# A change to a kernel

A Trainium2 kernel in raw Bass. Each change is traced through the code before it is run; then its result is given, and at the end why.

## The inputs

From the reference program:

~~~python
D_MODEL = 1024
BATCH = 1
SEQ = 512
DEPTH = 2
DEC_BATCH = 1
DEC_SEQ = 64
PAST_LEN = 128
CHUNK = 64
N_PAR_LAYERS = (DEPTH + 1) // 2
N_GM_LAYERS = DEPTH // 2
POOL_WINDOWS = (2, 4, 8, 16)
POOL_GROUPS = 4
POOL_GROUP_DIM = D_MODEL // 8
POOL_WIDTH = POOL_GROUPS * POOL_GROUP_DIM
POOL_STATE = max(POOL_WINDOWS) - 1
N_HEADS = 8
HEAD_DIM = D_MODEL // 16
N_KV_HEADS = 4
Q_PER_KV = N_HEADS // N_KV_HEADS
ATT_WIDTH = N_HEADS * HEAD_DIM
N_IDX_HEADS = 8
IDX_DIM = 64
TOPK_MAX = 256
Q_BLOCK = 128
ROPE_THETA = 500000.0
MIX_WIDTH = POOL_WIDTH + ATT_WIDTH
GM_CHUNK = 128
GM_HALF = D_MODEL
GM_GROUPS = 8
GM_GROUP_DIM = GM_HALF // GM_GROUPS
N_EXPERT_GROUPS = 4
EXPERTS_PER_GROUP = 8
N_EXPERTS = N_EXPERT_GROUPS * EXPERTS_PER_GROUP
TOPK_IN_GROUP = 2
D_EXPERT = D_MODEL // 4
MOE_BLOCK = 128
RMS_EPS = 1e-6
LN_EPS = 1e-5
kernel_name = "hybrid_pool_dsa_gmlp_hmoe_stream_step"
~~~

The reference program's inputs, by name, type and shape:

~~~text
x_prompt: float32 [1, 512, 1024]
x_sample: float32 [1, 64, 1024]
cache_k: float32 [1, 1, 128, 4, 64]
cache_v: float32 [1, 1, 128, 4, 64]
cache_idx_k: float32 [1, 1, 128, 64]
state_pool: float32 [1, 1, 15, 512]
norm_mix: float32 [2, 1024]
norm_ffn: float32 [2, 1024]
norm_final: float32 [1024]
par_w_in: float32 [1, 1024, 2120]
par_pool_w: float32 [1, 4, 128, 128]
par_pool_scale: float32 [1, 512]
par_w_out: float32 [1, 1024, 1024]
gm_w_in: float32 [1, 1024, 2048]
gm_ln_g: float32 [1, 1024]
gm_ln_b: float32 [1, 1024]
gm_ws: float32 [1, 8, 128, 128]
gm_bs: float32 [1, 8, 128]
gm_w_out: float32 [1, 1024, 1024]
moe_router_group: float32 [2, 1024, 4]
moe_router_expert: float32 [2, 1024, 32]
moe_w_gate: float32 [2, 32, 1024, 256]
moe_w_up: float32 [2, 32, 1024, 256]
moe_w_down: float32 [2, 32, 256, 1024]
~~~

## The kernel

This version passes the check below. Parts that the changes do not touch are left out, as marked.

~~~python
from contextlib import ExitStack
import numpy as np
import concourse.bass as bass
from concourse import mybir
F32 = mybir.dt.float32
BF16 = mybir.dt.bfloat16
I32 = mybir.dt.int32
U32 = mybir.dt.uint32
ALU = mybir.AluOpType
ACT = mybir.ActivationFunctionType
AX = mybir.AxisListType
P = 128
D = 1024
C = D // P
TP, TS = 512, 64
T = TP + TS
PAST = 128
ROWS = [P] * (TP // P) + [TS]
T0 = [P * j for j in range(len(ROWS))]
NT = len(ROWS)
PW_ = 512
# ... lines 22 to 28 left out
NE, EG, NGRP = 32, 8, 4
FE = 256
BLK = 64
PAIRS = NE * BLK // P
MAIN = NE * BLK
NOV = 18
NPB = PAIRS + NOV // 2
OOB = 1 << 15
# ... lines 37 to 44 left out
CON = {}
# ... lines 46 to 52 left out
def constants():
    con = np.zeros((P, NCON), np.float32)
    def put(name, a):
        lo, hi = CON[name]
# ... lines 57 to 80 left out
def build(nc, a, out):
    es = ExitStack()
    with es:
        sb = lambda name, shape, dt=F32: es.enter_context(nc.sbuf_tensor(name, shape, dt))
        sem = lambda name: es.enter_context(nc.semaphore(name))
        ps = [es.enter_context(nc.psum_tensor(f"bank{i}", [P, 512], F32)) for i in range(8)]
        dram = lambda name, shape, dt=F32: nc.dram_tensor(name, shape, dt, kind="Internal").ap()
        h_rows = [dram(f"h_rows{l}", [T, D]) for l in range(2)]
        y_rows = [dram(f"y_rows{l}", [2 * T, D]) for l in range(2)]
        x = sb("x", [P, NT, D])
        hT = sb("hT", [P, C, T])
        ring = sb("ring", [P, 24576])
        mid = sb("mid", [P, 7168])
        dw = sb("dw", [P, 2, C, 512])
# ... lines 95 to 103 left out
        tab = sb("tab", [P, NPB, 2], I32)
        m8 = sb("m8", [P, 8])
        gates = sb("gates", [P, NT, 2])
        gix = sb("gix", [P, 2, 2], I32)
        six = sb("six", [P, 2, 2], I32)
        ovf = sb("ovf", [P, NOV + 2], I32)
        def c_(name, n=None):
            lo, hi = CON[name]
# ... lines 112 to 119 left out
        qiT = cut(ring, 4 * T).rearrange("p (a t) -> p a t", a=4)
        kiT = cut(ring, TP)
        kiTs = cut(ring, PAST + TS)
        rl = cut(ring, 1024).rearrange("p (a n) -> p a n", a=2)
        pool_out = rl.rearrange("p a n -> p (a n)").rearrange("p (a n) -> p a n", a=2)
        sm = cut(ring, 1024).rearrange("p (a n) -> p a n", a=2)
        pr = cut(ring, 1024).rearrange("p (a n) -> p a n", a=2)
        pT = cut(ring, 1024).rearrange("p (a n) -> p a n", a=2)
        kdc = pT.rearrange("p a n -> p (a n)")[:, 0:640].rearrange("p (a n) -> p a n", a=5)
        kd = cut(ring, 1024).rearrange("p (b a n) -> p b a n", b=2, a=4)
        at[0] = 8192
        R = cut(ring, NT * QKV).rearrange("p (j n) -> p j n", j=NT)
        qT = cut(ring, 4 * T).rearrange("p (a t) -> p a t", a=4)
        kT = cut(ring, NKV * TP).rearrange("p (a t) -> p a t", a=NKV)
        kTs = cut(ring, NKV * (PAST + TS)).rearrange("p (a t) -> p a t", a=NKV)
        index = cut(ring, NT * TP).rearrange("p (j n) -> p j n", j=NT)
        vc = cut(ring, 256)
        kic = cut(ring, 64)
# ... lines 138 to 143 stand in the diff
        lng, lnb = ring[:, 21504:22528], ring[:, 22528:23552]
        wsm = ring[:, 23552:24576].rearrange("p (g n) -> p g n", g=8)
        hr = mid[:, 0:2048].rearrange("p (b n) -> p b n", b=2)
        junk = mid[:, 6144:7168]
        ckr = mid[:, 2048:2304]
        dT = mid[:, 0:4 * T].rearrange("p (g t) -> p g t", g=NG)
        line = mid[:, 2304:2304 + NG * LINE].rearrange("p (g t) -> p g t", g=NG)
        ta, tb = mid[:, 4728:4728 + LINE], mid[:, 4728 + LINE:4728 + 2 * LINE]
        rt = mid[:, 6144:6528].rearrange("p (a n) -> p a n", a=4)
        pw = mid[:, 6528:7040].rearrange("p (g n) -> p g n", g=NG)
        sp15 = sb("sp15", [HIST, 512])
        xg = hr
        xT = mid[:, 2048:4096].rearrange("p (b c n) -> p b c n", b=2, c=C)
# ... lines 157 to 163 stand in the diff
        def rcut(n, k=None):
            w = rq[:, rat[0]:rat[0] + n]
            rat[0] += n
# ... lines 167 to 172 left out
        lem = rcut(NT * NE, NT)
# ... lines 174 to 176 left out
        oh = [rcut(NT * NE, NT) for _ in range(2)]
        mbf = rcut(NT * NE // 2).bitcast(BF16).rearrange("p (j n) -> p j n", j=NT)
        cnt = rcut(NE)
        cnti = rcut(NE).bitcast(I32)
# ... lines 181 to 199 left out
        s_dw, s_dwf = [sem(f"dense_loaded{b}") for b in range(2)], sem("dense_used")
# ... lines 201 to 205 left out
        s_res = sem("residual_added")
# ... lines 207 to 220 left out
        s_tab, s_tabc = sem("slots_inverted"), sem("slot_tab_written")
        s_kvo, s_poo, s_gvo, s_out = sem("kv_out"), sem("pool_state_out"), sem("gm_v_out"), sem("y_out")
        s_wst, s_wsm, s_gps, s_gev = sem("ws_turned"), sem("ws_masked"), sem("gm_in_done"), sem("gelu_done")
# ... lines 224 to 230 stand in the diff
        s_xt, s_xte, s_gud = sem("x_turned"), sem("xT_copied"), sem("gate_up_done")
# ... lines 232 to 241 stand in the diff
        tasks = [("turn", 0)]
        tasks += [("proj", q, j) for q in (0, 1) for j in range(NT)]
        tasks += [("proj", 2, 0)] + [("turn", 1 + j) for j in range(NT)]
# ... lines 245 to 255 left out
        def _(sp):
            def dense(q):
                if q >= 2:
                    sp.wait_ge(s_dwf, q - 1)
                if q < 4:
                    lo = PW_ + order(q)
                    src = a["par_w_in"][0, :, lo:lo + QC].rearrange("(p c) n -> p c n", c=C)
                elif q == 4:
                    src = a["par_w_in"][0, :, 0:PW_].rearrange("(p c) n -> p c n", c=C)
                elif q < 7:
                    src = a["par_w_out"][0, :, (q - 5) * 512:(q - 4) * 512].rearrange("(c p) n -> p c n", c=C)
                elif q < 11:
                    lo = [1024, 1536, 0, 512][q - 7]
                    src = a["gm_w_in"][0, :, lo:lo + 512].rearrange("(p c) n -> p c n", c=C)
                else:
                    src = a["gm_w_out"][0, :, (q - 11) * 512:(q - 10) * 512].rearrange("(p c) n -> p c n", c=C)
                sp.dma_start(dw[:, q % 2, :, 0:src.shape[2]], src).then_inc(s_dw[q % 2], 16)
# ... lines 273 to 276 left out
                sp.dma_start(gain[:, :], src.partition_broadcast(P)).then_inc(s_gain, 16)
            def load_router(l):
                if l:
# ... lines 280 to 332 stand in the diff
            for j in range(1, 4):
                sp.dma_start(x[:, j, :], a["x_prompt"][0, P * j:P * j + P, :]).then_inc(s_xl[j], 16)
            sp.dma_start(x[0:TS, 4, :], a["x_sample"][0]).then_inc(s_xl[4], 16)
# ... lines 336 to 339 left out
            dense(0)
            dense(1)
# ... lines 342 to 347 left out
            for q in range(2, 7):
                dense(q)
            sp.wait_ge(s_rope, 2 * NT)
            for o, lo, w in ((2, OK_, 256), (3, OV, 256), (4, OKI, 64)):
                dst = out[o][0, 0] if o == 4 else out[o][0, 0].rearrange("t h d -> t (h d)")
                sp.dma_start(dst.rearrange("(j p) n -> p j n", p=P), R[:, 0:4, lo:lo + w]).then_inc(s_kvo, 16)
                dst = out[o + 4][0, 0] if o == 4 else out[o + 4][0, 0].rearrange("t h d -> t (h d)")
                sp.dma_start(dst, R[0:TS, 4, lo:lo + w]).then_inc(s_kvo, 16)
            sp.wait_ge(s_poe, 1)
            for k in range(2):
                sp.dma_start(out[5 + 4 * k][0, 0], pool_out[0:HIST, k, :]).then_inc(s_poo, 16)
            sp.wait_ge(s_kvo, 16 * 6)
# ... lines 360 to 369 stand in the diff
            combine(0)
            for b in range(2):
                sp.dma_start(*((lng, a["gm_ln_g"][0].partition_broadcast(P)) if b else
# ... lines 373 to 381 stand in the diff
            sp.wait_ge(s_ln, NT)
            sp.dma_start(out[10][0, 0], v[0:TS, 4, :]).then_inc(s_gvo, 16)
            dense(11)
# ... lines 385 to 391 stand in the diff
            combine(1)
            for j in range(NT):
                sp.wait_ge(s_h, 4 * NT + j + 1)
                dst = out[0][0, T0[j]:T0[j] + P, :] if j < 4 else out[1][0]
                sp.dma_start(dst, hr[0:ROWS[j], j % 2, :]).then_inc(s_hst[j % 2], 16)
# ... lines 397 to 400 left out
        def _(pool):
            done = [0]
            def link(ins):
                done[0] += 1
                ins.then_inc(s_pc, 1)
                pool.wait_ge(s_pc, done[0])
# ... lines 407 to 415 left out
            for g in range(NG):
                src, w = line[:, g, :], 1
                for i in range(g + 1):
                    dst = (ta, tb)[i % 2]
# ... lines 420 to 422 left out
                dst = (ta, tb)[(g + 1) % 2]
# ... lines 424 to 428 left out
            def carry(signal, to, before):
                pool.wait_ge(signal, before)
                pool.tensor_tensor(cell[:, to:to + 1], cell[:, 4:5], cell[:, 5:6], ALU.add).then_inc(signal, 1)
            def take_index(dst, l, i, n):
                pool.tensor_copy(dst, tab[:, bass.ds(i, 1), :].rearrange("p a v -> p (a v)")).then_inc(s_cry[l], 1)
                carry(s_cry[l], 2 * l, 2 * n + 1)
            def gather(l, i, b, n, turned=None):
                if turned is not None:
                    pool.wait_ge(s_xt, turned + PAIRS * l)
# ... lines 438 to 440 left out
            def scatter(l, i, b, n):
                pool.wait_ge(s_yea, i + 1 + PAIRS * l)
                pool.wait_ge(s_yed, i + 1 + PAIRS * l)
                take_index(six[:, b, :], l, i, n)
                pool.indirect_dma_start(y_rows[l], bass.IndirectOffsetOnAxis(ap=six[:, b, 1:2], axis=0), yb[:, b, :], None,
                                        bounds_check=2 * T - 1, oob_is_err=False).then_inc(s_sc[l][b], 16)
            for l in range(2):
                pool.wait_ge(s_tabc, l + 1)
# ... lines 449 to 455 left out
                    scatter(l, i, b, 2 * i + 3)
                with pool.Fori(0, PAIRS // 2 - 1) as r:
                    step(2 * r, 0)
# ... lines 459 to 483 stand in the diff
            def copy(dst, src):
                return act.activation(dst, src, ACT.Copy)
            def norm(n):
                def square(j):
                    if n == 0:
                        act.wait_ge(s_xl[j], 16)
                    else:
                        act.wait_ge(s_res, [0, 10, 15, 25, 30][n] - NT + j + 1)
                    act.activation(junk[0:ROWS[j], :], x[0:ROWS[j], j, :], ACT.Square, scale=D ** -0.5,
                                   accum_out=st[0:ROWS[j], j:j + 1]).then_inc(s_ssq, 1)
                    act.wait_ge(s_ssq, NT * n + j + 1)
                    act.activation(st[0:ROWS[j], 5 + j:6 + j], st[0:ROWS[j], j:j + 1], ACT.Sqrt, bias=eps[0:ROWS[j], 0:1]).then_inc(s_rs, 1)
                def hT_copy(j):
                    act.wait_ge(s_tp, NT * n + j + 1)
                    for k in range(2):
                        ins = copy(hT[:, 4 * k:4 * k + 4, T0[j]:T0[j] + ROWS[j]],
                                   ps[2 * (j % 2) + k][:, :].rearrange("p (c t) -> p c t", c=4)[:, :, 0:ROWS[j]])
                    ins.then_inc(s_ht, 1)
                square(0)
                for j in range(NT):
                    if j + 1 < NT:
                        square(j + 1)
                    if n < 4:
                        hT_copy(j)
            act.wait_ge(s_eps, 2)
            norm(0)
            for task in tasks:
# ... lines 511 to 525 left out
                elif task[0] == "turn":
# ... lines 527 to 534 left out
                    elif i < 6:
                        j = i - 1
                        copy(qiT[:, :, T0[j]:T0[j] + ROWS[j]], b0[:, :, 0:ROWS[j]])
                        dst = kiT[:, T0[j]:T0[j] + P] if j < 4 else kiTs[:, PAST:PAST + TS]
                        copy(dst, b1[:, 0, 0:ROWS[j]]).then_inc(s_te, 1)
                    else:
                        j = i - 6
                        copy(qT[:, :, T0[j]:T0[j] + ROWS[j]], b0[:, :, 0:ROWS[j]])
                        dst = kT[:, :, T0[j]:T0[j] + P] if j < 4 else kTs[:, :, PAST:PAST + TS]
                        copy(dst, b1[:, :, 0:ROWS[j]]).then_inc(s_te, 1)
# ... lines 545 to 560 left out
            def probsT(u):
# ... lines 562 to 565 left out
                src, dst = (z.rearrange("p (c n) -> p c n", c=4) for z in (ps[u % 2][:, :], pT[:, u % 2, :]))
                if b < 4:
                    copy(dst[:, 0:b + 1, :], src[:, 0:b + 1, :]).then_inc(s_pte, 1)
                else:
                    copy(dst[:, 0, 0:TS], src[:, 0, 0:TS])
                    copy(dst[0:TS, 1, 0:TS], src[0:TS, 1, 0:TS]).then_inc(s_pte, 1)
            def heads(k):
                b, g = k // NKV, k % NKV
                act.wait_ge(s_pv, 2 * k + 2)
                copy(hT[:, 4 + g, T0[b]:T0[b] + ROWS[b]], ps[4 + k % 2][:, 0:ROWS[b]]).then_inc(s_oe, 1)
# ... lines 576 to 593 left out
            def experts(l):
# ... lines 595 to 597 left out
                def turned(i, b, first=False):
                    act.wait_ge(s_xt, i + 1 + PAIRS * l)
                    if not first:
                        act.wait_ge(s_gud, i - 1 + PAIRS * l)
# ... lines 602 to 604 left out
                def rest(i, b, g, first=False, last=False):
                    act.wait_ge(s_gud, i + 1 + PAIRS * l)
                    if not (first and b == 0):
                        act.wait_ge(s_hh, i + PAIRS * l)
                    act.activation(sg, ps[2 + b][:, 0:FE], ACT.Silu).then_inc(s_sg, 1)
                    if not (last and b == 1):
                        turned(i + 1, 1 - b, first and b == 0)
                    act.wait_ge(s_dd, i + 1 + PAIRS * l)
                    if not first:
                        act.wait_ge(s_sc[l][b], 16 * g)
# ... lines 615 to 625 left out
                with act.If(npairs > 0):
                    with act.Fori(0, npairs) as m:
                        act.wait_ge(o_t[l], m + 1)
                        for k in range(2):
                            ins = copy(xT[:, 0, 4 * k:4 * k + 4, :], ps[k][:, :].rearrange("p (c t) -> p c t", c=4))
                        ins.then_inc(o_te[l], 1)
                        act.wait_ge(o_gu[l], m + 1)
                        act.activation(sg, ps[2][:, 0:FE], ACT.Silu).then_inc(o_sg[l], 1)
# ... lines 634 to 671 left out
            norm(3)
            experts(1)
            norm(4)
        @block.vector
        def _(dve):
            done = [0]
            def link(ins):
                done[0] += 1
                ins.then_inc(s_dc, 1)
                dve.wait_ge(s_dc, done[0])
            def inverse_root(r, square, root, e, dst):
                link(dve.reciprocal(dst, root))
                link(dve.scalar_tensor_tensor(st[0:r, 60:61], square, e, dst, ALU.add, ALU.mult))
# ... lines 685 to 694 stand in the diff
                        if n < 4:
                            dve.wait_ge(s_tp, NT * n + j - 1)
                        if n in (1, 3, 4):
                            before = {1: 0, 3: 1, 4: 2}[n] * (3 - j % 2) + j // 2
                            dve.wait_ge(s_hst[j % 2], 16 * before)
                    dve.scalar_tensor_tensor(hr[0:r, j % 2, :], x[0:r, j, :], st[0:r, 14 + j:15 + j], gain[0:r, :],
                                             ALU.mult, ALU.mult).then_inc(s_h, 1)
            def rope(j, lo, nh, dup, dst_n):
                r = ROWS[j]
                hv = R[0:r, j, lo:lo + nh * HD].rearrange("p (h d) -> p h d", h=nh)
# ... lines 705 to 708 left out
                dve.tensor_tensor(t[0], x1, co, ALU.mult)
                dve.tensor_tensor(t[1], x2, si, ALU.mult)
                dve.tensor_tensor(t[2], x2, co, ALU.mult)
# ... lines 712 to 731 left out
            def index_add(b):
                r, n = ROWS[b], nkeys(b)
                acc = index[0:r, b, 0:n]
                for h in range(NIH):
# ... lines 736 to 738 left out
                    if h == 0:
                        dve.tensor_scalar(acc, rl[0:r, u % 2, 0:n], wi, None, ALU.mult).then_inc(s_ia, 1)
                    else:
                        dve.scalar_tensor_tensor(acc, rl[0:r, u % 2, 0:n], wi, acc, ALU.mult, ALU.add).then_inc(s_ia, 1)
                    dve.wait_ge(s_ia, u + 1)
            def top_k(b):
# ... lines 745 to 751 left out
                dve.tensor_scalar(acc, acc, 0.5 * (NEG_SEL + NEG_ADM), NEG, ALU.is_gt, ALU.mult).then_inc(s_mb, 1)
# ... lines 753 to 763 left out
            def masked(u):
# ... lines 765 to 773 left out
                dve.tensor_tensor_reduce(sm[0:r, u % 2, 0:n], ps[2 + u % 2][0:r, 0:n], index[0:r, b, 0:n], 1.0, -3.0e38,
                                         ALU.add, ALU.max, st[0:r, 20 + u % 2:21 + u % 2]).then_inc(s_sm, 1)
                dve.wait_ge(s_sm, u + 1)
                dve.tensor_scalar(st[0:r, 10 + u % 2:11 + u % 2], st[0:r, 20 + u % 2:21 + u % 2], -SCALE, None,
                                  ALU.mult).then_inc(s_nm, 1)
            def normed(u):
# ... lines 780 to 783 left out
                dve.tensor_scalar(pr[0:r, u % 2, 0:n], pr[0:r, u % 2, 0:n], st[0:r, 22 + u % 2:23 + u % 2], None,
                                  ALU.mult).then_inc(s_pr, 1)
# ... lines 786 to 790 left out
            def dense_out(k):
                for n in range(2 * NT):
# ... lines 793 to 796 left out
                    dve.tensor_tensor(xs, xs, ps[4 + n % 4][0:r, :], ALU.add).then_inc(s_res, 1)
            def route(l):
# ... lines 799 to 817 left out
                dve.tensor_tensor(mbf, oh[0], oh[1], ALU.add).then_inc(s_m, 1)
# ... lines 819 to 827 left out
                link(dve.scalar_tensor_tensor(slt, pp, float(BLK), dlt.unsqueeze(1).to_broadcast([P, NT, NE]), ALU.is_ge, ALU.mult))
                link(dve.tensor_tensor(slt, slt, pp, ALU.add))
                link(dve.tensor_tensor(slt, slt, bc("base"), ALU.add))
                for k in range(2):
                    link(dve.tensor_tensor(slo, slt, oh[k], ALU.mult))
                    link(dve.tensor_reduce(slf[:, :, k:k + 1], slo, AX.X, ALU.add))
# ... lines 834 to 840 left out
                link(dve.tensor_tensor(ohh, c_("iota")[:, 0:NPB].unsqueeze(1).to_broadcast([P, 2 * NT, NPB]),
                                       slh[:, 0].unsqueeze(2).to_broadcast([P, 2 * NT, NPB]), ALU.is_equal))
                parts = c_("parts", 2).rearrange("p h (a v) -> p h a v", v=2)
                for h in range(2):
# ... lines 845 to 850 stand in the diff
                link(dve.tensor_copy(ov2[:, NOV:NOV + 1], inc[:, NE - 1:NE]))
# ... lines 852 to 860 stand in the diff
                link(dve.tensor_tensor(gdf[:, :, 0:1], gdf[:, :, 0:1], gdf[:, :, 1:2], ALU.mult))
                link(dve.reciprocal(gates[:, :, 0:1], gdf[:, :, 0:1]))
                link(dve.tensor_tensor(gates[:, :, 1:2], gates[:, :, 0:1], gsm[:, :, 1:2], ALU.mult))
            def experts(l):
                def pair(i, b, g, first=False):
                    dve.wait_ge(s_sg, i + 1 + PAIRS * l)
                    if not (first and b == 0):
                        dve.wait_ge(s_ht2, i + PAIRS * l)
                    dve.tensor_tensor(hh, sg, ps[2 + b][:, FE:2 * FE], ALU.mult).then_inc(s_hh, 1)
                    dve.wait_ge(s_ht2, i + 1 + PAIRS * l)
                    if not first:
                        dve.wait_ge(s_dd, i - 1 + PAIRS * l)
                    dve.tensor_copy(hhT[:, b], ps[4][:, 0:256].rearrange("p (c n) -> p c n", c=2)).then_inc(s_hte, 1)
                    dve.wait_ge(s_dd, i + 1 + PAIRS * l)
                    if not first:
                        dve.wait_ge(s_sc[l][b], 16 * g)
                    dve.tensor_copy(yb[:, b, 0:512], ps[6][:, :]).then_inc(s_yed, 1)
                pair(0, 0, 0, True)
                pair(1, 1, 0, True)
                with dve.Fori(1, PAIRS // 2) as r:
                    pair(2 * r, 0, r)
                    pair(2 * r + 1, 1, r)
                dve.wait_ge(s_ovf, l + 1)
                npairs = dve.value_load(ovf[0:1, NOV + 1:NOV + 2], min_val=0, max_val=NOV // 2)
                with dve.If(npairs > 0):
                    with dve.Fori(0, npairs) as m:
                        dve.wait_ge(o_sg[l], m + 1)
                        dve.tensor_tensor(hh, sg, ps[2][:, FE:2 * FE], ALU.mult).then_inc(o_h[l], 1)
                        dve.wait_ge(o_ht[l], m + 1)
                        dve.tensor_copy(hhT[:, 0], ps[4][:, 0:256].rearrange("p (c n) -> p c n", c=2)).then_inc(o_hte[l], 1)
                        dve.wait_ge(o_d[l], m + 2)
# ... lines 892 to 904 stand in the diff
            dense_out(0)
            zero_logits(0)
# ... lines 907 to 913 stand in the diff
                                        c_("tri").unsqueeze(1).to_broadcast([P, 4, P]), ALU.mult)
            ins.then_inc(s_wsm, 1)
            dve.wait_ge(s_gml, 48)
            for j in range(NT):
# ... lines 918 to 924 left out
                dve.scalar_tensor_tensor(v[0:r, j, :], v[0:r, j, :], st[0:r, 36 + 2 * j:37 + 2 * j], lng[0:r, :], ALU.subtract, ALU.mult).then_inc(s_vc, 1)
# ... lines 926 to 928 left out
                dve.scalar_tensor_tensor(v[0:r, j, :], v[0:r, j, :], st[0:r, 51 + j:52 + j], lnb[0:r, :], ALU.mult, ALU.add).then_inc(s_ln, 1)
            def mix_out(j):
# ... lines 931 to 936 left out
                for k in range(2):
                    ins = dve.tensor_tensor(v[0:r, j, k * 512:k * 512 + 512].rearrange("p (g n) -> p g n", g=4),
                                            ps[2 * (j % 2) + k][0:r, :].rearrange("p (g n) -> p g n", g=4),
                                            gbias[0:r, 4 * k:4 * k + 4].unsqueeze(2).to_broadcast([r, 4, P]), ALU.add)
                ins.then_inc(s_mxe, 1)
                dve.wait_ge(s_mxe, j + 1)
            def gate(n):
# ... lines 944 to 947 left out
                dve.tensor_tensor(vs, vs, ut[0:r, n % 2, :], ALU.mult).then_inc(s_gu, 1)
# ... lines 949 to 952 left out
                gate(3 * NT + j)
            dense_out(1)
            zero_logits(1)
# ... lines 956 to 962 stand in the diff
                return pe.transpose(dst, src, ident[0:k, 0:k])
            def norm_turn(n, j):
                r = ROWS[j]
# ... lines 966 to 968 left out
                for c in range(C):
                    ins = turn(ps[2 * (j % 2) + c // 4][:, (c % 4) * P:(c % 4) * P + r], hr[0:r, j % 2, c:D:C], r)
# ... lines 971 to 976 left out
            for task in tasks:
                if task[0] == "proj":
# ... lines 979 to 989 left out
                    if j == NT - 1:
                        pe.wait_ge(s_pps, n + 1)
                        pe.nop().then_inc(s_dwf, 1)
                elif task[0] == "pool":
# ... lines 994 to 1002 left out
                    if m == 7:
                        pe.wait_ge(s_pps, n + 1)
                        pe.nop().then_inc(s_dwf, 1)
# ... lines 1006 to 1031 left out
                else:
# ... lines 1033 to 1038 left out
                    lo = 64 * (h % 2)
                    keys = kiTs if b == 4 else kiT
                    pe.matmul(ps[2 + u % 2][0:ROWS[b], 0:nkeys(b)], qiT[lo:lo + 64, h // 2, T0[b]:T0[b] + ROWS[b]],
                              keys[lo:lo + 64, 0:nkeys(b)], start=True, stop=True).then_inc(s_is, 1)
            def scores(u):
# ... lines 1044 to 1049 left out
                lo, g = 64 * (h % 2), h // 2
                keys = kTs if b == 4 else kT
                pe.matmul(ps[2 + u % 2][0:ROWS[b], 0:nkeys(b)], qT[lo:lo + 64, g, T0[b]:T0[b] + ROWS[b]],
                          keys[lo:lo + 64, g, 0:nkeys(b)], start=True, stop=True).then_inc(s_s, 1)
# ... lines 1054 to 1066 left out
            def values(u):
                b, h = u // NH, u % NH
                r, k2, lo = ROWS[b], u // 2, 64 * (h % 2)
# ... lines 1070 to 1100 left out
            def dense_out(k, ready):
                for n in range(2 * NT):
# ... lines 1103 to 1107 left out
                    if n >= 4:
                        pe.wait_ge(s_res, 15 * k + n - 3)
# ... lines 1110 to 1113 left out
                    if j == NT - 1:
                        pe.wait_ge(s_ops, 10 * k + n + 1)
                        pe.nop().then_inc(s_dwf, 1)
            def route(l):
# ... lines 1118 to 1133 left out
                for j in range(NT):
                    for i in range(j + 1):
                        k, r = ROWS[i], ROWS[j]
                        w = cbf[0:k, 0, 0:r] if i == j else cbf[0:k, 1, 0:r]
                        pe.matmul(ps[5][0:r, NE * j:NE * j + NE], w, mbf[0:k, i, :], start=(i == 0), stop=(i == j))
# ... lines 1139 to 1143 left out
                for i in range(2 * NT):
                    for h in range(2):
                        r = ROWS[i // 2]
                        ins = pe.matmul(ps[5][:, 192:192 + 2 * NPB], ohl[0:r, i, :], sval[0:r, h, i].rearrange("p q v -> p (q v)"),
                                        start=(i == 0 and h == 0), stop=(i == 2 * NT - 1 and h == 1))
                ins.then_inc(s_tab, 1)
            def experts(l):
                def turn_rows(b):
# ... lines 1152 to 1162 stand in the diff
                        ins = turn(ps[4][:, c * P:(c + 1) * P], hh[:, c:FE:2], P)
                    return ins
                def down(b):
                    for c in range(2):
                        for hf in range(2):
                            for k in range(2):
                                ins = pe.matmul(ps[6 + hf][64 * k:64 * k + 64, :], hhT[:, b, c, 64 * k:64 * k + 64],
                                                wdn[b][:, k, c, hf * 512:hf * 512 + 512], start=(c == 0), stop=(c == 1))
                    return ins
                def turned(i, b, g, first=False):
                    pe.wait_ge(s_xg[l][b], 16 * g)
# ... lines 1174 to 1185 stand in the diff
                    if not (first and b == 0):
                        pe.wait_ge(s_hte, i + PAIRS * l)
                    turn_hidden().then_inc(s_ht2, 1)
                    pe.wait_ge(s_wd[l][b], 32 * g)
                    pe.wait_ge(s_hte, i + 1 + PAIRS * l)
                    if not (first and b == 0):
                        pe.wait_ge(s_yea, i + PAIRS * l)
# ... lines 1193 to 1207 stand in the diff
                    with pe.Fori(0, npairs) as m:
# ... lines 1209 to 1219 stand in the diff
            def mixer_ready(n, j):
                if n < NT:
                    pe.wait_ge(s_oe, NKV * (j + 1))
# ... lines 1223 to 1235 left out
            def gm_in(n):
# ... lines 1237 to 1246 left out
                if j == NT - 1:
                    pe.wait_ge(s_gps, n + 1)
                    pe.nop().then_inc(s_dwf, 1)
# ... lines 1250 to 1301 left out
~~~

## The check

Each version is built for the chip and then run in the instruction-level simulator with its race detector on. The run must end, and the outputs must be finite and agree with the reference within bounds. A version can fail by a data race, a semaphore race, a deadlock, NaN or inf, wrong values, a read of memory that it has not written, or a refusal by the build. The simulator fills memory that was never written with NaN and refuses most reads of bytes that still belong to an earlier tile.

## Change 1, to the kernel above

~~~diff
--- before.py
+++ after.py
@@ -138,6 +138,7 @@
         kdi = cut(ring, 256).rearrange("p (b n) -> p b n", b=2)
         assert at[0] <= 24576
         wgu = [ring[:, 12288 * b:12288 * b + 8192].rearrange("p (e c n) -> p e c n", e=2, c=C) for b in range(2)]
+        wgu.append(dw)
         wdn = [ring[:, 12288 * b + 8192:12288 * b + 12288].rearrange("p (e c n) -> p e c n", e=2, c=2) for b in range(2)]
         ut = ring[:, 20480:21504].rearrange("p (b n) -> p b n", b=2)
         wsr = ring[:, 20480:21504].rearrange("p (g n) -> p g n", g=8)
@@ -157,7 +158,7 @@
         yb = mid[:, 4096:6144].rearrange("p (b n) -> p b n", b=2)
         sg, hh = mid[:, 6144:6400], mid[:, 6400:6656]
         hhT = mid[:, 6656:7168].rearrange("p (b c n) -> p b c n", b=2, c=2)
-        cb = mid[:, 0:4096].rearrange("p (b k n) -> p b k n", b=2, k=2)
+        cb = ring[:, 10240:20480].rearrange("p (j k n) -> p j k n", j=NT, k=2)
         v = mid[:, 2048:7168].rearrange("p (j n) -> p j n", j=NT)
         rq = hT[:, :, :].rearrange("p c t -> p (c t)")
         rat = [0]
@@ -224,7 +225,7 @@
         s_ln, s_mx, s_mxe, s_gu, s_gt, s_gte = (sem("v_normed"), sem("mixed"), sem("mixed_copied"), sem("gated"),
                                                sem("gated_turned"), sem("gated_copied"))
         L2 = range(2)
-        s_wgu = [[sem(f"gate_up_loaded{l}{b}") for b in range(2)] for l in L2]
+        s_wgu = [[sem(f"gate_up_loaded{l}{b}") for b in range(3)] for l in L2]
         s_wd = [[sem(f"down_loaded{l}{b}") for b in range(2)] for l in L2]
         s_xg = [[sem(f"gathered{l}{b}") for b in range(2)] for l in L2]
         s_sc = [[sem(f"scattered{l}{b}") for b in range(2)] for l in L2]
@@ -232,10 +233,10 @@
         s_sg, s_hh, s_ht2 = sem("silu_done"), sem("hidden"), sem("hidden_turned")
         s_hte, s_dd, s_yea, s_yed = sem("hiddenT"), sem("down_done"), sem("y_by_act"), sem("y_by_dve")
         s_moe = [sem(f"moe_done{l}") for l in L2]
-        s_cl = [[sem(f"y_loaded{l}{b}") for b in range(2)] for l in L2]
+        s_cl = [sem(f"y_loaded{j}") for j in range(NT)]
         s_cry, o_cry = ([sem(f"{n}{l}") for l in L2] for n in ("carried", "ov_carried"))
-        o_w, o_xg, o_t, o_te, o_gu = ([sem(f"ov_{n}{l}") for l in L2] for n in
-                                      ("weights", "gathered", "turned", "xT", "gate_up"))
+        o_wgu, o_wd, o_xg, o_t, o_te, o_gu = ([sem(f"ov_{n}{l}") for l in L2] for n in
+                                              ("gate_up_loaded", "down_loaded", "gathered", "turned", "xT", "gate_up"))
         o_sg, o_h, o_ht, o_hte, o_d, o_y, o_sc = ([sem(f"ov_{n}{l}") for l in L2] for n in
                                                   ("silu", "hidden", "hid_turned", "hiddenT", "down", "y", "scattered"))
         IDX_TILES = [1, 2, 3, 4]
@@ -280,53 +281,65 @@
                     sp.wait_ge(s_lg, 1)
                 sp.dma_start(wr[:, :, 0:4], a["moe_router_group"][l].rearrange("(p c) n -> p c n", c=C)).then_inc(s_wr, 16)
                 sp.dma_start(wr[:, :, 4:36], a["moe_router_expert"][l].rearrange("(p c) n -> p c n", c=C)).then_inc(s_wr, 16)
-            def gate_up(l, e, dst, signal):
-                sp.dma_start(dst[:, :, 0:FE], a["moe_w_gate"][l, e].rearrange("(p c) n -> p c n", c=C)).then_inc(signal, 16)
-                sp.dma_start(dst[:, :, FE:2 * FE], a["moe_w_up"][l, e].rearrange("(p c) n -> p c n", c=C)).then_inc(signal, 16)
-            def down(l, e, dst, signal):
-                sp.dma_start(dst, a["moe_w_down"][l, e].rearrange("(p c) n -> p c n", c=2)).then_inc(signal, 16)
-            def pair_gu(l, i, b):
+            def gate_ups(l, e0, dst, signal, ks=(0, 1)):
+                for k in ks:
+                    for lo, w in ((0, "moe_w_gate"), (FE, "moe_w_up")):
+                        sp.dma_start(dst[:, k, :, lo:lo + FE], a[w][l, bass.ds(e0 + k, 1)]
+                                     .rearrange("e (p c) n -> p (e c) n", c=C)).then_inc(signal, 16)
+            def downs(l, e0, dst, signal):
                 for k in range(2):
-                    gate_up(l, 2 * i + k, wgu[b][:, k], s_wgu[l][b])
-            def pair_dn(l, i, b):
-                for k in range(2):
-                    down(l, 2 * i + k, wdn[b][:, k], s_wd[l][b])
+                    sp.dma_start(dst[:, k], a["moe_w_down"][l, bass.ds(e0 + k, 1)]
+                                 .rearrange("e (p c) n -> p (e c) n", c=2)).then_inc(signal, 16)
             def store_rows(n, l):
                 for j in range(NT):
                     sp.wait_ge(s_h, NT * n + j + 1)
                     sp.dma_start(h_rows[l][T0[j]:T0[j] + ROWS[j], :], hr[0:ROWS[j], j % 2, :]).then_inc(s_hst[j % 2], 16)
             def experts(l):
-                def pair(i, b):
-                    sp.wait_ge(s_gud, i - 1 + PAIRS * l)
-                    for k in range(2):
-                        e = 2 * i + k
-                        sp.dma_start(wgu[b][:, k, :, 0:FE], a["moe_w_gate"][l, bass.ds(e, 1)].rearrange("e (p c) n -> p (e c) n", c=C)).then_inc(s_wgu[l][b], 16)
-                        sp.dma_start(wgu[b][:, k, :, FE:2 * FE], a["moe_w_up"][l, bass.ds(e, 1)].rearrange("e (p c) n -> p (e c) n", c=C)).then_inc(s_wgu[l][b], 16)
+                def gu(i, b, used):
+                    sp.wait_ge(s_gud, used + PAIRS * l)
+                    gate_ups(l, 2 * i, wgu[b], s_wgu[l][b])
+                def dn(i, b):
                     sp.wait_ge(s_dd, i - 1 + PAIRS * l)
-                    for k in range(2):
-                        sp.dma_start(wdn[b][:, k], a["moe_w_down"][l, bass.ds(2 * i + k, 1)].rearrange("e (p c) n -> p (e c) n", c=2)).then_inc(s_wd[l][b], 16)
-                with sp.Fori(1, PAIRS // 2) as r:
-                    pair(2 * r, 0)
-                    pair(2 * r + 1, 1)
+                    downs(l, 2 * i, wdn[b], s_wd[l][b])
+                gu(3, 0, 1)
+                dn(2, 0)
+                gu(4, 1, 2)
+                dn(3, 1)
+                with sp.Fori(2, PAIRS // 2 - 1) as r:
+                    dn(2 * r, 0)
+                    gu(2 * r + 1, 0, 2 * r)
+                    dn(2 * r + 1, 1)
+                    gu(2 * r + 2, 1, 2 * r + 1)
+                dn(PAIRS - 2, 0)
+                gu(PAIRS - 1, 0, PAIRS - 2)
+                dn(PAIRS - 1, 1)
+                if l == 0:
+                    for q in (7, 8):
+                        dense(q)
                 sp.wait_ge(s_ovf, l + 1)
                 npairs = sp.value_load(ovf[0:1, NOV + 1:NOV + 2], min_val=0, max_val=NOV // 2)
                 with sp.If(npairs > 0):
                     with sp.Fori(0, npairs) as m:
                         sp.wait_ge(o_d[l], m + 1)
-                        for k in range(2):
-                            e = sp.value_load(ovf[0:1, bass.ds(2 * m + k, 1)], min_val=0, max_val=NE - 1)
-                            sp.dma_start(wgu[0][:, k, :, 0:FE], a["moe_w_gate"][l, bass.ds(e, 1)].rearrange("e (p c) n -> p (e c) n", c=C)).then_inc(o_w[l], 16)
-                            sp.dma_start(wgu[0][:, k, :, FE:2 * FE], a["moe_w_up"][l, bass.ds(e, 1)].rearrange("e (p c) n -> p (e c) n", c=C)).then_inc(o_w[l], 16)
-                            sp.dma_start(wdn[0][:, k], a["moe_w_down"][l, bass.ds(e, 1)].rearrange("e (p c) n -> p (e c) n", c=2)).then_inc(o_w[l], 16)
+                        es_ = [sp.value_load(ovf[0:1, bass.ds(2 * m + k, 1)], min_val=0, max_val=NE - 1) for k in range(2)]
+                        for k, e in enumerate(es_):
+                            for lo, w in ((0, "moe_w_gate"), (FE, "moe_w_up")):
+                                sp.dma_start(wgu[1][:, k, :, lo:lo + FE], a[w][l, bass.ds(e, 1)]
+                                             .rearrange("e (p c) n -> p (e c) n", c=C)).then_inc(o_wgu[l], 16)
+                        for k, e in enumerate(es_):
+                            sp.dma_start(wdn[0][:, k], a["moe_w_down"][l, bass.ds(e, 1)]
+                                         .rearrange("e (p c) n -> p (e c) n", c=2)).then_inc(o_wd[l], 16)
                 with sp.Else():
                     pass
+            def third_pair(l):
+                for k in (1, 0):
+                    sp.wait_ge(s_dwf, 6 * (l + 1) + 1 - k)
+                    gate_ups(l, 4, wgu[2], s_wgu[l][2], (k,))
             def combine(l):
                 sp.wait_ge(s_moe[l], 1)
                 for j in range(NT):
-                    if j >= 2:
-                        sp.wait_ge(s_res, 15 * l + 10 + j - 1)
-                    sp.dma_start(cb[0:ROWS[j], j % 2], y_rows[l][2 * T0[j]:2 * (T0[j] + ROWS[j]), :]
-                                 .rearrange("(p k) n -> p k n", k=2)).then_inc(s_cl[l][j % 2], 16)
+                    sp.dma_start(cb[0:ROWS[j], j], y_rows[l][2 * T0[j]:2 * (T0[j] + ROWS[j]), :]
+                                 .rearrange("(p k) n -> p k n", k=2)).then_inc(s_cl[j], 16)
             sp.dma_start(x[:, 0, :], a["x_prompt"][0, 0:P, :]).then_inc(s_xl[0], 16)
             sp.dma_start(con[:, :], a["con"]).then_inc(s_con, 16)
             load_gain(0)
@@ -360,10 +373,9 @@
             sp.wait_ge(s_poo, 16 * 2)
             sp.wait_ge(s_pv, NU)
             for i in range(2):
-                pair_gu(0, i, i)
-                pair_dn(0, i, i)
-            dense(7)
-            dense(8)
+                gate_ups(0, 2 * i, wgu[i], s_wgu[0][i])
+                downs(0, 2 * i, wdn[i], s_wd[0][i])
+            third_pair(0)
             store_rows(1, 0)
             load_gain(2)
             experts(0)
@@ -373,9 +385,10 @@
                                (lnb, a["gm_ln_b"][0].partition_broadcast(P)))).then_inc(s_gml, 16)
             sp.dma_start(wsr, a["gm_ws"][0].rearrange("g t s -> t g s")).then_inc(s_gml, 16)
             load_router(1)
-            pair_gu(1, 0, 0)
-            pair_dn(1, 0, 0)
-            pair_gu(1, 1, 1)
+            gate_ups(1, 0, wgu[0], s_wgu[1][0])
+            sp.wait_ge(s_res, 15)
+            downs(1, 0, wdn[0], s_wd[1][0])
+            gate_ups(1, 2, wgu[1], s_wgu[1][1])
             load_gain(3)
             dense(9)
             dense(10)
@@ -385,7 +398,8 @@
             dense(12)
             sp.wait_ge(s_gt, NT)
             sp.wait_ge(s_gu, 2 * NT)
-            pair_dn(1, 1, 1)
+            downs(1, 2, wdn[1], s_wd[1][1])
+            third_pair(1)
             store_rows(3, 1)
             load_gain(4)
             experts(1)
@@ -459,25 +473,27 @@
                     step(2 * r + 1, 1)
                 scatter(l, PAIRS - 2, 0, 2 * PAIRS - 2)
                 scatter(l, PAIRS - 1, 1, 2 * PAIRS - 1)
-                for b in range(2):
-                    pool.wait_ge(s_sc[l][b], 16 * PAIRS // 2)
                 pool.wait_ge(s_ovf, l + 1)
                 npairs = pool.value_load(ovf[0:1, NOV + 1:NOV + 2], min_val=0, max_val=NOV // 2)
                 with pool.If(npairs > 0):
                     with pool.Fori(0, npairs) as m:
-                        for dst in (gix, six):
-                            pool.tensor_copy(dst[:, 0, :], tab[:, bass.ds(m + PAIRS, 1), :].rearrange("p a v -> p (a v)")).then_inc(o_cry[l], 1)
-                        carry(o_cry[l], 2 * l + 1, 5 * m + 2)
+                        pool.tensor_copy(gix[:, 0, :], tab[:, bass.ds(m + PAIRS, 1), :].rearrange("p a v -> p (a v)")).then_inc(o_cry[l], 1)
+                        carry(o_cry[l], 2 * l + 1, 6 * m + 1)
                         pool.indirect_dma_start(xg[:, 0, :], None, h_rows[l], bass.IndirectOffsetOnAxis(ap=gix[:, 0, 0:1], axis=0),
                                                 bounds_check=T - 1, oob_is_err=False).then_inc(o_xg[l], 16)
                         pool.wait_ge(o_y[l], 2 * m + 2)
-                        carry(o_cry[l], 2 * l + 1, 5 * m + 3)
+                        pool.wait_ge(s_sc[l][0], 16 * PAIRS // 2)
+                        carry(o_cry[l], 2 * l + 1, 6 * m + 2)
+                        pool.tensor_copy(six[:, 0, :], tab[:, bass.ds(m + PAIRS, 1), :].rearrange("p a v -> p (a v)")).then_inc(o_cry[l], 1)
+                        carry(o_cry[l], 2 * l + 1, 6 * m + 4)
                         pool.indirect_dma_start(y_rows[l], bass.IndirectOffsetOnAxis(ap=six[:, 0, 1:2], axis=0), yb[:, 0, :], None,
                                                 bounds_check=2 * T - 1, oob_is_err=False).then_inc(o_sc[l], 16)
                         pool.wait_ge(o_sc[l], 16 * m + 16)
-                        carry(o_cry[l], 2 * l + 1, 5 * m + 4)
+                        carry(o_cry[l], 2 * l + 1, 6 * m + 5)
                 with pool.Else():
                     pass
+                for b in range(2):
+                    pool.wait_ge(s_sc[l][b], 16 * PAIRS // 2)
                 pool.nop().then_inc(s_moe[l], 1)
         @block.scalar
         def _(act):
@@ -685,10 +701,14 @@
                 link(dve.tensor_tensor(st[0:r, 60:61], st[0:r, 60:61], dst, ALU.mult))
                 link(dve.tensor_scalar(st[0:r, 60:61], st[0:r, 60:61], -0.5, 1.5, ALU.mult, ALU.add))
                 link(dve.tensor_tensor(dst, dst, st[0:r, 60:61], ALU.mult))
-            def norm(n):
+            def norm(n, first=None):
+                if first:
+                    first(0)
                 dve.wait_ge(s_gain, 16 * (n + 1))
                 for j in range(NT):
                     r = ROWS[j]
+                    if first and j + 1 < NT:
+                        first(j + 1)
                     dve.wait_ge(s_rs, NT * n + j + 1)
                     inverse_root(r, st[0:r, j:j + 1], st[0:r, 5 + j:6 + j], 1e-6, st[0:r, 14 + j:15 + j])
                     if j >= 2:
@@ -845,6 +865,9 @@
                     for k in range(2):
                         ins = dve.tensor_tensor(sval[:, h, :, :, k], ohh, parts[:, h, :, k:k + 1].to_broadcast([P, 2 * NT, NPB]), ALU.mult)
                 ins.then_inc(s_slot, 1)
+                dve.wait_ge(s_tab, l + 1)
+                dve.tensor_scalar(tab[:, :, :], ps[5][:, 192:192 + 2 * NPB].rearrange("p (q v) -> p q v", v=2), float(OOB), None,
+                                  ALU.add).then_inc(s_tabc, 1)
                 link(dve.tensor_tensor(ov1, c_("iota")[:, 0:NOV].unsqueeze(2).to_broadcast([P, NOV, NE]), inc.unsqueeze(1).to_broadcast([P, NOV, NE]), ALU.is_ge))
                 link(dve.tensor_reduce(ov2[:, 0:NOV].unsqueeze(2), ov1, AX.X, ALU.add))
                 link(dve.tensor_scalar(ov2[:, 0:NOV], ov2[:, 0:NOV], float(NE - 1), None, ALU.min))
@@ -852,9 +875,6 @@
                 link(dve.tensor_scalar(ov2[:, NOV + 1:NOV + 2], inc[:, NE - 1:NE], 1.0, None, ALU.add))
                 link(dve.tensor_copy(ovf[:, :], ov2))
                 dve.tensor_scalar(ovf[:, NOV + 1:NOV + 2], ovf[:, NOV + 1:NOV + 2], 1, None, ALU.logical_shift_right).then_inc(s_ovf, 1)
-                dve.wait_ge(s_tab, l + 1)
-                dve.tensor_scalar(tab[:, :, :], ps[5][:, 192:192 + 2 * NPB].rearrange("p (q v) -> p q v", v=2), float(OOB), None,
-                                  ALU.add).then_inc(s_tabc, 1)
                 dve.wait_ge(s_ge, l + 1)
                 link(dve.tensor_reduce(gdf[:, :, 0:1], gex, AX.X, ALU.add))
                 link(dve.tensor_scalar(gdf[:, :, 1:2], gsm[:, :, 1:2], 1.0, None, ALU.add))
@@ -892,13 +912,13 @@
                         dve.tensor_copy(yb[:, 0, 0:512], ps[6][:, :]).then_inc(o_y[l], 1)
                 with dve.Else():
                     pass
-                for j in range(NT):
-                    r = ROWS[j]
-                    dve.wait_ge(s_cl[l][j % 2], 16 * (j // 2 + 1))
-                    link(dve.scalar_tensor_tensor(x[0:r, j, :], cb[0:r, j % 2, 0, :], gates[0:r, j, 0:1], x[0:r, j, :],
-                                                  ALU.mult, ALU.add))
-                    dve.scalar_tensor_tensor(x[0:r, j, :], cb[0:r, j % 2, 1, :], gates[0:r, j, 1:2], x[0:r, j, :],
-                                             ALU.mult, ALU.add).then_inc(s_res, 1)
+            def combine(l, j):
+                r = ROWS[j]
+                dve.wait_ge(s_cl[j], 16 * (l + 1))
+                link(dve.scalar_tensor_tensor(x[0:r, j, :], cb[0:r, j, 0, :], gates[0:r, j, 0:1], x[0:r, j, :],
+                                              ALU.mult, ALU.add))
+                dve.scalar_tensor_tensor(x[0:r, j, :], cb[0:r, j, 1, :], gates[0:r, j, 1:2], x[0:r, j, :],
+                                         ALU.mult, ALU.add).then_inc(s_res, 1)
             def zero_logits(l):
                 dve.wait_ge(s_res, 15 * l + 10)
                 dve.memset(ps[4][64:P, 144:180], 0.0).then_inc(s_lz, 1)
@@ -907,7 +927,7 @@
             norm(1)
             route(0)
             experts(0)
-            norm(2)
+            norm(2, lambda j: combine(0, j))
             dve.wait_ge(s_wst, 1)
             for k in range(2):
                 ins = dve.tensor_tensor(wsm[:, 4 * k:4 * k + 4, :], ps[k][:, :].rearrange("p (g n) -> p g n", g=4),
@@ -956,7 +976,7 @@
             norm(3)
             route(1)
             experts(1)
-            norm(4)
+            norm(4, lambda j: combine(1, j))
         @block.tensor
         def _(pe):
             def turn(dst, src, k):
@@ -1152,11 +1172,11 @@
                     for c in range(C):
                         ins = turn(ps[c // 4][:, (c % 4) * P:(c % 4 + 1) * P], xg[:, b, c:D:C], P)
                     return ins
-                def up(b):
+                def up(b, w):
                     for c in range(C):
                         for k in range(2):
                             ins = pe.matmul(ps[2 + b][64 * k:64 * k + 64, :], xT[:, b, c, 64 * k:64 * k + 64],
-                                            wgu[b][:, k, c, :], start=(c == 0), stop=(c == C - 1))
+                                            w[:, k, c, :], start=(c == 0), stop=(c == C - 1))
                     return ins
                 def turn_hidden():
                     for c in range(2):
@@ -1174,12 +1194,12 @@
                     if not first:
                         pe.wait_ge(s_xte, i + PAIRS * l)
                     turn_rows(b).then_inc(s_xt, 1)
-                def pair(i, b, g, first=False, last=False):
-                    pe.wait_ge(s_wgu[l][b], 64 * g)
+                def pair(i, b, g, w, gw, first=False, last=False):
+                    pe.wait_ge(s_wgu[l][w], 64 * gw)
                     pe.wait_ge(s_xte, i + 1 + PAIRS * l)
                     if not first:
                         pe.wait_ge(s_hh, i - 1 + PAIRS * l)
-                    up(b).then_inc(s_gud, 1)
+                    up(b, wgu[w]).then_inc(s_gud, 1)
                     if not (last and b == 1):
                         turned(i + 1, 1 - b, g + b)
                     pe.wait_ge(s_hh, i + 1 + PAIRS * l)
@@ -1193,15 +1213,17 @@
                         pe.wait_ge(s_yed, i + PAIRS * l)
                     down(b).then_inc(s_dd, 1)
                 turned(0, 0, 1, True)
-                pair(0, 0, 1, True)
-                pair(1, 1, 1, True)
-                with pe.Fori(1, PAIRS // 2 - 1) as r:
-                    pair(2 * r, 0, r + 1)
-                    pair(2 * r + 1, 1, r + 1)
-                pair(PAIRS - 2, 0, PAIRS // 2)
+                pair(0, 0, 1, 0, 1, first=True)
+                pair(1, 1, 1, 1, 1, first=True)
+                pair(2, 0, 2, 2, 1)
+                pair(3, 1, 2, 0, 2)
+                with pe.Fori(2, PAIRS // 2 - 1) as r:
+                    pair(2 * r, 0, r + 1, 1, r)
+                    pair(2 * r + 1, 1, r + 1, 0, r + 1)
+                pair(PAIRS - 2, 0, PAIRS // 2, 1, PAIRS // 2 - 1)
                 pe.wait_ge(s_dd, PAIRS - 1 + PAIRS * l)
                 pe.nop().then_inc(o_d[l], 1)
-                pair(PAIRS - 1, 1, PAIRS // 2, last=True)
+                pair(PAIRS - 1, 1, PAIRS // 2, 0, PAIRS // 2, last=True)
                 pe.wait_ge(s_ovf, l + 1)
                 npairs = pe.value_load(ovf[0:1, NOV + 1:NOV + 2], min_val=0, max_val=NOV // 2)
                 with pe.If(npairs > 0):
@@ -1209,11 +1231,12 @@
                         pe.wait_ge(o_xg[l], 16 * m + 16)
                         turn_rows(0).then_inc(o_t[l], 1)
                         pe.wait_ge(o_te[l], m + 1)
-                        pe.wait_ge(o_w[l], 96 * m + 96)
-                        up(0).then_inc(o_gu[l], 1)
+                        pe.wait_ge(o_wgu[l], 64 * m + 64)
+                        up(0, wgu[1]).then_inc(o_gu[l], 1)
                         pe.wait_ge(o_h[l], m + 1)
                         turn_hidden().then_inc(o_ht[l], 1)
                         pe.wait_ge(o_hte[l], m + 1)
+                        pe.wait_ge(o_wd[l], 32 * m + 32)
                         down(0).then_inc(o_d[l], 1)
                 with pe.Else():
                     pass
~~~

### Trace

1. The hunks, in order.
   - `wgu.append(dw)` makes the dense buffer a third gate/up buffer.
   - `cb` moves from `mid[:, 0:4096]` to `ring[:, 10240:20480]`, with five slots.
   - Semaphores: `s_wgu` has three per layer, `s_cl` has five in all, and `o_w` splits into `o_wgu` and `o_wd`.
   - SP: new `gate_ups`, `downs` and `third_pair`, an expert schedule over three buffers, `dense(7)`/`dense(8)` moved after the expert loads, overflow gate/up into `wgu[1]`, and `combine` without back-pressure.
   - SP main: `third_pair(0)`, `third_pair(1)` and a wait `s_res` 15.
   - Pool overflow: the `s_sc` waits move behind the `If`; gather and scatter indices are copied separately.
   - DVE: `combine` is interleaved in `norm`; the `tab` write precedes the overflow list.
   - PE: `up(b, w)` with new load counts, and overflow waits split.

2. Does `third_pair` overwrite dense weights in use? For l=0, k=1 waits `s_dwf` 6, so q=0..5 are used; slot 1 last held q=5. k=0 waits 7, and slot 0 last held q=6. For l=1 the waits are 12 and 13, covering q=11 and q=12. Each k posts 32, so `s_wgu[l][2]` reaches 64, which `pair(2, 0, 2, 2, 1)` waits for. Shape `[P, 2, C, 512]` fits `w[:, k, c, :]`. `dense(7)` and `dense(8)` follow `gu(PAIRS - 1, 0, PAIRS - 2)`, which waits `s_gud` 14, so pair 2 has been read. Closed.

3. Do the load counts agree? Buffer 0 holds pairs 0, 3, 5, ..., 15; buffer 1 holds 1, 4, 6, ..., 14. At r=2, pair 4 waits 64·2 on buffer 1 (its second load), and pair 5 waits 64·3 on buffer 0 (its third). At r=6, pair 12 is the sixth load and pair 13 the seventh. Pair 14 waits 7 loads and pair 15 waits 8. Both match.
   Reuse: `gu(3,0,1)` follows pair 0; `gu(4,1,2)` follows pair 1; at r=2 `gu(5,0,4)` follows pair 3 and `gu(6,1,5)` follows pair 4; `gu(15,0,14)` follows pair 13. Down loads wait `s_dd` i-1, which frees pair i-2. SP's waits refer only to pairs whose weights were issued earlier, so no cycle forms.

4. Does the overflow weight load hit live data? It uses `wgu[1]` and `wdn[0]`, and waits `o_d` m+1. The initial `o_d` comes after `pe.wait_ge(s_dd, PAIRS - 1 + PAIRS * l)`, so pair 14, the last user of both, is done. Later trips wait for the preceding `down(0)`. Each trip posts 64 on `o_wgu` and 32 on `o_wd`, matching PE's waits. Closed.

5. Does `cb` collide in `ring`? 5·2·1024 = 10240 columns end at 20480, over the tail of `wdn[0]` and all of `wgu[1]`. `combine(l)` waits `s_moe[l]`, raised after both `s_sc` waits, so the matmuls have finished. At l=0 the next loads into these columns follow `sp.wait_ge(s_res, 15)`: 10 dense additions plus 5 combines. `gate_ups(1, 0, wgu[0])`, before that wait, ends at column 8192. The gain, bias and `wsr` loads start at 20480. `s_cl[j]` reaches 16 then 32, matching `16 * (l + 1)`. Closed.

6. Is `norm(2)` with `first` cyclic or stale? Combines 0 and 1 precede the wait `s_rs` for j=0; ACT's `square(j)` waits `s_res` 11+j, which those raise. The `hr` write comes after `s_cl`, hence after `s_moe` and the last use of `xg`. Reading `x` comes behind `s_rs`, itself behind the combine. `tab` earlier in `route` needs only `s_tab`, which depends on `s_slot`, already raised. Closed.

7. Pool overflow counters. The gather index copy gives 6m+1; its carry gives 6m+2; after `o_y` another carry gives 6m+3; the scatter index copy gives 6m+4; carries give 6m+5 and 6m+6. The next trip starts at 6(m+1)+1. Every `before` argument matches. `gix[:, 0]`: scatter 14 waited `s_yea` 15, which lies behind the use of gather 14. `six[:, 0]` is rewritten only after `s_sc[l][0]` reaches 16·16//2 = 128, so scatter 14 is done. These close.

8. Who guards `yb[:, 0]` now? Pair 14's scatter reads it: `pool.indirect_dma_start(y_rows[l], ..., yb[:, b, :], None, ...)`, with completion as the eighth 16 of `s_sc[l][0]`. The old code waited 128 on both semaphores before the overflow gather, so all later work inherited completion. The new code issues the gather first and waits 128 only after `pool.wait_ge(o_y[l], 2 * m + 2)`. But `o_y` is raised by the write itself: `dve.tensor_copy(yb[:, 0, 0:512], ps[6][:, :]).then_inc(o_y[l], 1)`. For m=0 the wait follows the overwrite that it should precede.

9. Does another edge order that write? DVE in the overflow waits `o_sg`, `o_ht` and `o_d` m+2, and the copy comes directly after the last. `o_d` 2 comes from PE's `down(0)`, behind `o_xg`, `o_te`, `o_h`, `o_wgu` and `o_wd`. `o_xg` is the overflow gather's completion; Pool issued that gather after issuing scatters 14 and 15, without waiting for them. The weight loads lie behind `s_dd` 15, not behind scatter 14. DVE's own last wait on `s_sc[l][0]` was at r=7, 16·7 = 112, which is scatter 12. Thus no printed wait for scatter 14's own count of `s_sc[l][0]` lies on a path to that write.

10. Could the shared Pool queue supply the order? The Trainium skill, in its DMA page, says that within one queue of one engine a later descriptor's completion shows that earlier reads finished, though not earlier writes; it names the completion semaphore as the ordering a kernel author has. That could make the overwrite harmless on the chip if both transfers share every engine's queue. Whether the race detector credits it is not shown. The author's separate 128 wait for `six`, after the gather has completed, treats completion as needing its own semaphore. ACT's overflow `yb` write stands in left-out lines; the printed DVE write already has the gap.

11. Is it reached? Only if `npairs > 0`, when some expert has more than `BLK` = 64 rows; the average is 1152/32 = 36. The input draw is not printed. Later trips are safe, since `o_sc` and the 128 wait precede the next gather.

12. Weighing: weight rotation, `dw` sharing, `cb` and counters close. The remaining fault is scatter 14's read of `yb[:, 0]` against the first overflow trip's write, with no completion wait between. It depends on an overflow occurring and on the detector not crediting queue order. The forecast is a data race; values would probably still agree, because the gather and matmuls delay the write.

Verdict before the run: it fails with a data race (chance of passing: 36 in 100).

### Result

The version passed the check.

## Why change 1 passed

A near version failed with a data race:

~~~text
RaceCondition: Single-core race (core 0)
WRITE(ring) without proper synchronization with prior op WRITE(ring) that updates gate_up_loaded00 to 80, but this WRITE only waited on gate_up_loaded00 >= 64. Both are SDMA packets (numbered per (queue, engine) ring, over the whole run, in the order their producers registered them): prior is packets on HWDGE queue of SP (qSPDynamicHW) engines 0,1,2,3,4,5,6,7,8,9,10,11,12,13,14,15 (#54 on engine 0); current is packets on HWDGE queue of SP (qSPDynamicHW) engines 0,1,2,3,4,5,6,7,8,9,10,11,12,13,14,15 (#66 on engine 0): same ring (engine 0), but no packet from #54 up to (not including) #66 carrie [cut]
[cut]
~~~

From that version to this one (the hunks that bear on the fault; one other is left out):

~~~diff
--- before.py
+++ after.py
@@ -296,17 +296,21 @@
                     sp.dma_start(h_rows[l][T0[j]:T0[j] + ROWS[j], :], hr[0:ROWS[j], j % 2, :]).then_inc(s_hst[j % 2], 16)
             def experts(l):
-                def gu(i, b):
-                    sp.wait_ge(s_gud, i - 2 + PAIRS * l)
+                def gu(i, b, used):
+                    sp.wait_ge(s_gud, used + PAIRS * l)
                     gate_ups(l, 2 * i, wgu[b], s_wgu[l][b])
                 def dn(i, b):
                     sp.wait_ge(s_dd, i - 1 + PAIRS * l)
                     downs(l, 2 * i, wdn[b], s_wd[l][b])
-                gu(3, 0)
-                with sp.Fori(1, PAIRS // 2 - 1) as r:
+                gu(3, 0, 1)
+                dn(2, 0)
+                gu(4, 1, 2)
+                dn(3, 1)
+                with sp.Fori(2, PAIRS // 2 - 1) as r:
                     dn(2 * r, 0)
-                    gu(2 * r + 2, 1)
+                    gu(2 * r + 1, 0, 2 * r)
                     dn(2 * r + 1, 1)
-                    gu(2 * r + 3, 0)
+                    gu(2 * r + 2, 1, 2 * r + 1)
                 dn(PAIRS - 2, 0)
+                gu(PAIRS - 1, 0, PAIRS - 2)
                 dn(PAIRS - 1, 1)
                 if l == 0:
~~~

The easiest place to break was the reuse of a gate/up buffer. Buffer 0 holds pairs 0, 3, 5, ..., 15, so pair 5 may load only after pair 3's matmuls, at `s_gud` 4.

In the near version `gu(5, 0)` came at r=1 behind `sp.wait_ge(s_gud, i - 2 + PAIRS * l)`, that is 3: only pairs 0, 1 and 2 were done. Those prove pair 0's load of buffer 0 (`gate_up_loaded00` at 64), not pair 3's. `dn(3, 1)` waited `s_dd` 2, which proves no more. The message fits: the prior write raises the semaphore to 80, the first of pair 3's four transfers, and the next write to `ring` was ordered only behind 64.

Now `gu(2 * r + 1, 0, 2 * r)` gives 4 at r=2. PE reaches `s_gud` 4 only after `pair(3, 1, 2, 0, 2)` waited for 128. Buffer 1 has `gu(2 * r + 2, 1, 2 * r + 1)`, pair 6 after pair 4 at 5. The last load, `gu(PAIRS - 1, 0, PAIRS - 2)`, waits 14, after pair 13.

The deciding rule comes from the code and message: a refill must wait for the last pair that used that buffer.

The trace in hindsight. Step 3 closed the real risk with correct counts. The verdict went wrong in steps 10 and 12, over scatter 14's read of `yb[:, 0]`; steps 8 and 9 are right only that no printed wait for scatter 14's own count of `s_sc[l][0]` comes before the first trip's DVE write.

Step 10 had a fact that may close the gap, then set it aside because a 128 wait guards `six`. That wait protects `six` before its rewrite, and comes too late to guard `yb` against the first trip's write. Pool issues the overflow gather after scatter 14; the DVE write lies behind `pe.wait_ge(o_xg[l], 16 * m + 16)`. The Trainium skill's DMA page says that within one engine's queue a later descriptor's completion means earlier ones have finished reading, and that only one SWDGE queue is allocated. The hazard is write after read, so that rule likely covers it where both use the same engines.

Step 11 left open whether the overflow loop ran at all. The pass does not tell these two explanations apart. The passing version still lacks an explicit scatter 14 wait before the first trip's printed DVE write; that write on a chip is not run.

To carry over. When buffer rotation changes from two to three buffers, derive each refill's wait from the last pair that used that buffer, not from a fixed distance. For a missing DMA wait, first separate a pending read from a pending write, since on the same engine's queue a later data descriptor's completion by itself shows only that earlier reads finished.
